# A change to a kernel

A Trainium2 kernel in Tile. Each change is traced through the code before it is run; then its result is given, and at the end why.

## The inputs

From the reference program:

~~~python
D_MODEL = 1024
BATCH = 1
SEQ = 256
DEPTH = 2
CONV_WIDTH = D_MODEL // 2
CONV_HEADS = 8
CONV_K = 3
POOL_WIDTH = D_MODEL // 2
POOL_WINDOWS = (2, 4, 8, 16)
POOL_GROUPS = len(POOL_WINDOWS)
POOL_GROUP_DIM = POOL_WIDTH // POOL_GROUPS
MIX_WIDTH = CONV_WIDTH + POOL_WIDTH
IN_COLS = 4 * CONV_WIDTH + 2 * POOL_WIDTH
NORM_EPS = 1e-6
N_MIXERS = 4
HEAD_DIM = 64
Q_BLOCK = 128
D_FF = 2816
EPS = 1e-6
NEG = -1e30
FORCE = 1e9
NSA_HQ = 16
NSA_HKV = 4
CMP_BLOCK = 32
CMP_STRIDE = 16
CMP_HIDDEN = 256
SEL_BLOCK = 64
SEL_TOPK = 16
NSA_WINDOW = 512
NSA_IN = NSA_HQ * HEAD_DIM + 6 * NSA_HKV * HEAD_DIM + 3 * NSA_HQ
DIFF_H = 8
DIFF_IN = 3 * DIFF_H * 2 * HEAD_DIM
GDN_H = 8
GDN_DK = 128
GDN_DV = 128
GDN_CONV = 4
GDN_CHUNK = 64
GDN_QKV = GDN_H * (2 * GDN_DK + GDN_DV)
GDN_IN = GDN_QKV + 2 * GDN_H + GDN_H * GDN_DV
SWA_HQ = 16
SWA_HKV = 4
SWA_WINDOW = 128
SWA_IN = (SWA_HQ + 2 * SWA_HKV) * HEAD_DIM
f32 = jnp.float32
_drawn_inputs = setup_inputs
def setup_inputs(seed=0):
    out = dict(first_inputs(seed))
    for name, value in second_inputs(seed + 1).items():
        if name != "x":
            out[name + "_2"] = value
    return out
def setup_inputs(seed=0):
    import zlib
    import numpy as np
    out = dict(_drawn_inputs(seed))
    spreads = {}
    factors = {'g_post': 2.785,
     'ffn1_norm_2': 5.364,
     'mix_norm_2': 3.338,
     'ffn2_norm_2': 6.351,
     'nsa_q_norm_2': 8.0,
     'nsa_k_norm_2': 8.0,
     'nsa_cmp_pos_2': 8.0,
     'diff_q_norm_2': 5.885,
     'diff_k_norm_2': 7.162,
     'diff_subln_2': 7.621}
    for name, (base, spread) in spreads.items():
        noise = np.random.default_rng([zlib.crc32(name.encode()), seed]).standard_normal(out[name].shape)
        drawn = base * np.exp(spread * noise) if base else spread * noise
        out[name] = __import__('jax').numpy.asarray(drawn.astype(out[name].dtype))
    for name, factor in factors.items():
        out[name] = (out[name] * factor).astype(out[name].dtype)
    return out
~~~

## The kernel

This version passes the check below. Parts that the changes do not touch are left out, as marked.

~~~python
import math
from contextlib import ExitStack
import numpy as np
import concourse.bass as bass
import concourse.tile as tile
from concourse import mybir
from concourse._compat import with_exitstack
F32 = mybir.dt.float32
F32R = mybir.dt.float32r
I32 = mybir.dt.int32
AF = mybir.ActivationFunctionType
ALU = mybir.AluOpType
AX = mybir.AxisListType
T = 256
# ... lines 15 to 17 left out
NFF = DFF // 128
# ... lines 19 to 24 left out
NSLOPE = [2.0 ** (-8.0 * i / 16) for i in range(1, 17)]
DSLOPE = [2.0 ** (-8.0 * i / 8) for i in range(1, 9)]
LAM_INIT = 0.8 - 0.6 * math.exp(-0.3)
RING_RAW, RING_HI, RING_LO = 4, 3, 3
CW = 2048
NKM = 6
GAP_WIN = 2
KMAN = 0
DTAIL = ((0, 2), (1, 2), (2, 2), (3, 2), (0, 3), (1, 3), (2, 3), (3, 3))
DPREP = (7, 11, 13)
DORD = (("dqk", 0), ("dv", 0), ("dqk", 1), ("dqk", 2), ("dqk", 3), ("dv", 1))
DNORM = ((0, 1, 3, 5, 6),
         (0, 0, 2, 5, 6),
         (0, 0, 1, 4, 5),
         (0, 0, 1, 6, 6))
DSEQ = ("S0", "M0", "S1", "X0", "M1", "G0", "X1", "T0", "G1", "T1", "V0", "V1", "N1", "N2", "N3", "O")
DAT = ((15, 16, 16, 18, 18, 18, 18, 18, 18, 19, 19, 20, 22, 22, 26, 26),
       (30, 30, 31, 31, 32, 32, 32, 32, 32, 34, 34, 34, 35, 37, 38, 39),
# ... lines 43 to 48 stand in the diff
          ("gap", 0): [(1, 4, 1), (1, 5, 1), (1, 6, 1), (1, 7, 1)]}
ADA_PE = [(l, j) for v in ADA_AT.values() for l, j, pe in v if pe]
URG = 300
RS_A, RS_B, RS_C = 0.3755206278511626, -3.334403276049452, 4.9973733441164345
class Layout:
    def __init__(self):
        self.cols = {}
        self.n = 0
    def add(self, name, n):
        self.cols[name] = (self.n, n)
        self.n += n
CL = Layout()
for _n, _w in (("ident", 128), ("ones", 128), ("nbias", 384),
               ("cbias", 30), ("valid", 2), ("invalid", 2), ("corr", 64), ("nsl", 32), ("nsl4", 32), ("invs", 16), ("invd", 32)):
    CL.add(_n, _w)
PL = Layout()
for _n, _w in (("g_pre", 16), ("b_ada", 48), ("g_post", 16), ("ccol", 8), ("w_conv", 24), ("pool_scale", 8),
               ("ffn1", 16), ("mix", 16), ("ffn2", 16), ("kn0", 1), ("kn12", 2), ("qn", 1), ("dqn", 1), ("dkn", 1), ("subln", 1), ("pos", 32),
# ... lines 67 to 69 left out
def weave(prep, post):
    hi, lo = prep
    n, m = len(lo), len(post)
    out = list(hi)
    i = j = 0
    while i < n or j < m:
        if j < m and (i >= n or j * n <= i * m):
            out.append(post[j])
            j += 1
        else:
            out.append(lo[i])
            i += 1
    return out
class Stream:
    def __init__(self, nc, pool):
        self.nc, self.pool = nc, pool
        self.src, self.raw, self.hl, self.done = [], [], [], []
# ... lines 87 to 89 left out
    def add(self, ap, cols, split=True):
        self.src.append((ap, cols, split))
        self.raw.append(None)
        self.hl.append(None)
        self.done.append(False)
# ... lines 95 to 99 left out
            t = self.pool.tile([128, CW], F32, tag="raw", name=f"raw{i}", bufs=RING_RAW)
# ... lines 101 to 108 left out
    def ahead(self, i, n):
        while n and i + 1 < len(self.src):
            i += 1
            n -= self.src[i][2]
        return i
    def prep(self, upto):
        nc = self.nc
        hi, lo = [], []
        while self.npd <= min(upto, len(self.src) - 1):
# ... lines 118 to 122 left out
            def alloc(i=i):
                h = self.pool.tile([128, CW], F32R, tag="hi", name=f"hi{i}", bufs=RING_HI)
                l = self.pool.tile([128, CW], F32R, tag="lo", name=f"lo{i}", bufs=RING_LO)
                self.hl[i] = (h, l)
            npiece = 2 if cols >= 512 else 1
            w = cols // npiece
            for p in range(npiece):
                def fh(i=i, p=p, w=w, alloc=alloc):
                    if p == 0:
                        alloc()
                    sl = slice(p * w, (p + 1) * w)
                    nc.scalar.copy(self.hl[i][0][:, sl], self.raw[i][:, sl])
                def fl(i=i, p=p, w=w, last=(p == npiece - 1)):
                    h, l = self.hl[i]
                    sl = slice(p * w, (p + 1) * w)
                    nc.vector.tensor_tensor(l[:, sl], self.raw[i][:, sl], h[:, sl].bitcast(F32), op=ALU.subtract)
                    if last:
                        self.finish(i)
                hi.append(fh)
                lo.append(fl)
        return hi, lo
PHASES = ("first", 0, "nsa", 1, 2, "diff", 3)
@with_exitstack
def body(ctx: ExitStack, tc, d, out, phases=PHASES):
    nc = tc.nc
    V, A, PE = nc.vector, nc.scalar, nc.tensor
    sb = ctx.enter_context(tc.tile_pool(name="sb", bufs=1))
    ps = ctx.enter_context(tc.tile_pool(name="ps", bufs=1, space=bass.MemoryType.PSUM))
    st = Stream(nc, sb)
    def mm(o, lhsT, rhs, start, stop):
        PE.matmul(o, lhsT, rhs, start=start, stop=stop, skip_group_check=True)
    def mm3(o, wh, wl, ah, al, start, stop):
        mm(o, wh, ah, start, False)
        mm(o, wh, al, False, False)
        mm(o, wl, ah, False, stop)
    def t512(name, dt=F32):
        return sb.tile([128, 512], dt, tag="t512", name=name, bufs=8)
    def t256(name):
        return sb.tile([128, 256], F32, tag="t256", name=name, bufs=4)
    def tiny(name, n):
        return sb.tile([128, 64], F32, tag="tiny", name=name, bufs=12)[:, :n]
    def pmm(name):
        return ps.tile([128, 512], F32, tag="mm", name=name, bufs=4)
    def p_s(name):
        return ps.tile([128, 512], F32, tag="s", name=name, bufs=2)
    def p_pt(name):
        return ps.tile([128, 512], F32, tag="pt", name=name, bufs=1)
    def p_o(name):
        return ps.tile([128, 512], F32, tag="o", name=name, bufs=1)
    cst = sb.tile([128, CL.n], F32, name="cst")
    par = sb.tile([128, PL.n], F32, name="par")
    x = sb.tile([128, KD, T], F32, name="x")
    xhl = sb.tile([128, KD, 2, T], F32R, name="xhl")
    xh, xl = xhl[:, :, 0, :], xhl[:, :, 1, :]
    S2 = sb.tile([128, 512], F32, name="S2")
    rB = sb.tile([128, T], F32, name="rB")
    def C(name):
        o, n = CL.cols[name]
        return cst[:, o:o + n]
    def P(name):
        o, n = PL.cols[name]
        return par[:, o:o + n]
    regA = sb.tile([128, NFF * T], F32, tag="regA", name="regA0")
# ... lines 186 to 189 left out
    regB = sb.tile([128, NFF * T], F32R, tag="regB", name="regB0")
# ... lines 191 to 198 left out
    sid = {}
    def add(key, ap, cols, split=True):
        sid[key] = st.add(ap, cols, split)
    def add_first():
# ... lines 203 to 205 left out
        for nm, lo, hi in (("win", NKM, 12), ("wout", 0, 4), ("gap", 0, 1)):
            for j in range(lo, hi):
                if nm != "gap":
                    add((nm, 0, j), d[nm][0, j], 2048)
# ... lines 210 to 212 left out
                for l, i, pe in ADA_AT.get((nm, j), ()):
# ... lines 214 to 220 left out
    def add_ffn(n):
        for j in range(NFF):
            add(("fin", n, j), d["fin"][n, j], 2048)
        for j in range(4):
            for q, (k0, k1) in enumerate(FK):
                add(("fout", n, j, q), d["fout"][n, j, :, k0 * 256:k1 * 256], (k1 - k0) * 256)
    FK = ((0, 8), (8, 15), (15, 22))
    def add_nsa():
        for nm in ("kc", "vc"):
            add((nm,), d["n_" + nm], 2048)
        for nm in ("nk", "gt", "w1", "nq0", "w1b", "nv", "nq1"):
            if nm[:2] == "w1":
                o = 2 * (nm == "w1b")
                for i in range(o, o + 2):
                    add(("w1", i), d["n_w1"][i], 2048, False)
            elif nm == "gt":
                add(("gt",), d["n_gt"], 8 * 128)
            else:
                for i in range(2):
                    add((nm, i), d[nm][i], 2048)
# ... lines 241 to 244 left out
        for nm, g in DORD:
# ... lines 246 to 258 left out
    state = {"pend": [], "done": False}
    LA = 2
    def run(quanta, pre=(), bg=()):
        for f in pre:
            f()
        n, m, e = len(quanta), len(bg), 0
        for i, q in enumerate(quanta):
            q()
            while e < (i + 1) * m // n:
                bg[e]()
                e += 1
        while e < m:
            bg[e]()
            e += 1
# ... lines 273 to 277 left out
    def in_order(on):
        if on:
            state["man"] = tc.manual_schedule(engines=MAN)
            state["man"].__enter__()
        elif state.get("man"):
            state.pop("man").__exit__(None, None, None)
    def step(key, quanta, post, pre=(), extra_bg=(), keep=False):
        i = sid[key] if key is not None else None
        preps = st.prep(st.ahead(i, LA)) if i is not None else ([], [])
        pend = list(state["pend"])
# ... lines 288 to 290 left out
    def pair_quanta(pt, key, ah, al, ks, koff=0, first=True, last=True, order="j", per=4):
        seq = []
        if order == "j":
            seq = [(j, k) for j in range(2) for k in ks]
        else:
            seq = [(j, k) for k in ks for j in range(2)]
        out = []
        for a in range(0, len(seq), per):
            def f(a=a):
                h, l = st.hl[sid[key]]
                for n in range(a, min(a + per, len(seq))):
                    j, k = seq[n]
                    w = slice(k * 256 + j * 128, k * 256 + (j + 1) * 128)
                    if order == "j":
                        s_ = first and k == ks[0]
                    else:
                        s_ = first and n == 0
                    mm3(pt[:, j * 256:(j + 1) * 256], h[:, w], l[:, w], ah(k + koff), al(k + koff),
                        s_, last and k == ks[-1])
            out.append(f)
        return out
    def wide_quanta(pts, key, ab, ks, koff=0, first=True, last=True, order="j", per=4):
        seq = [(j, k) for j in range(2) for k in ks] if order == "j" else [(j, k) for k in ks for j in range(2)]
        out = []
        for a in range(0, len(seq), per):
            def f(a=a):
                h, l = st.hl[sid[key]]
                for j, k in seq[a:a + per]:
                    w = slice(k * 256 + j * 128, k * 256 + (j + 1) * 128)
                    both = ab(k + koff)
                    mm(pts[j], h[:, w], both, first and k == ks[0], False)
                    mm(pts[j][:, 0:256], l[:, w], both[:, 0:256], False, last and k == ks[-1])
# ... lines 323 to 330 left out
        V.tensor_tensor(a, y, y, op=ALU.mult)
        V.tensor_tensor(b, a, v, op=ALU.mult)
        V.scalar_tensor_tensor(a, b, RS_B, b, op0=ALU.add, op1=ALU.mult)
        V.scalar_tensor_tensor(y, a, RS_C, y, op0=ALU.add, op1=ALU.mult)
        V.tensor_tensor(a, y, y, op=ALU.mult)
# ... lines 336 to 338 left out
    def stats(halves, given=None):
# ... lines 340 to 387 left out
    def first():
# ... lines 389 to 414 left out
                def f():
                    r = st.raw[sid["ada", l, j]]
                    V.tensor_tensor_reduce(out=scr, in0=r[:, i * 1024:(i + 1) * 1024], in1=cact, scale=1.0, scalar=0.0,
                                           op0=ALU.mult, op1=ALU.add, accum_out=mod[:, l, 2 * j + i:2 * j + i + 1])
                    if i == 1:
                        st.finish(sid["ada", l, j])
                        ada_fin(l, j, mod[:, l, 2 * j:2 * j + 2])
# ... lines 422 to 425 left out
            def f():
                c["t"] = t256("hx")
                V.scalar_tensor_tensor(c["t"], x[:, k, :], G1[:, l, k:k + 1], rB, op0=ALU.mult, op1=ALU.mult)
                A.activation(xh[:, k, :], c["t"], AF.Identity, bias=SH[:, l, k:k + 1])
# ... lines 430 to 433 left out
        pp = [sb.tile([128, 384], F32, name=f"pp{i}", tag="P", bufs=5)[:, 0:16 + T] for i in range(2)]
# ... lines 435 to 442 left out
        def post_pool(pt, l, g):
            cell = {}
            def a():
# ... lines 446 to 453 left out
                s_ = 1
# ... lines 455 to 546 left out
        def y_quanta(pv, l, m):
            half, part = m % 2, 1 - m // 2
            seq = [(t_, i) for t_ in range(2) for i in range(4)]
            if m < 3:
                seq = [(t_, i) for i in range(4) for t_ in range(2)]
            out_ = []
            for a0 in range(0, 8, 2):
                def f(a0=a0):
                    h, lo = st.hl[sid["wout", l, m]]
                    for t_, i in seq[a0:a0 + 2]:
                        k = part * 4 + i
                        tsl = slice(k * 256 + t_ * 128, k * 256 + (t_ + 1) * 128)
                        w = slice(i * 512, (i + 1) * 512)
                        mm(pv[t_], yh[:, tsl], h[:, w], k == 4, False)
                        mm(pv[t_], yl[:, tsl], h[:, w], False, False)
                        mm(pv[t_], yh[:, tsl], lo[:, w], False, k == 3)
# ... lines 563 to 566 left out
            def f():
                r = st.raw[sid["ada", l, j]]
                p = cell["p"] = bank("ad")
                for k in range(8):
                    g = k % 3
                    mm(p[g * 32:(g + 1) * 32, 0:256], cst_c[:, k, :], r[:, k * 256:(k + 1) * 256], k < 3, k > 4)
                t_ = cell["t"] = t256("adr")
                A.copy(t_[0:96], p[0:96, 0:256])
                st.finish(sid["ada", l, j])
# ... lines 576 to 581 left out
        def ada_at(nm, j):
            fs = []
# ... lines 584 to 598 left out
        hi, lo = st.prep(sid["wk", 0])
# ... lines 600 to 604 left out
                def f(i=i):
                    h, l = st.hl[sid["wk", k]]
                    for j in range(2):
                        w = slice(i * 256 + j * 128, i * 256 + (j + 1) * 128)
                        mm3(kpt[i][:, j * 256:(j + 1) * 256], h[:, w], l[:, w], X_H(k), X_L(k), k == 0 and j == 0, k == 7)
# ... lines 610 to 617 left out
        for l in range(2):
# ... lines 619 to 634 left out
            for j in range(NKM if l == 0 else 0, 12):
# ... lines 636 to 643 left out
                post = win_post(pt, j)
# ... lines 645 to 672 left out
    def boundary():
        pend = state["pend"]
        cut = len(pend) - 3
        state["pend"] = []
        return pend[:cut], pend[cut:]
    def ffn(n, gnext, final=False):
        half = NFF // 2
        gab = [sb.tile([128, half, 2, T], F32R, tag=f"reg{r}", name=f"g{r}{n}") for r in "AB"]
        gg = lambda k: gab[k // half][:, k % half]
        def post_in(pt, j):
# ... lines 683 to 691 left out
            def b():
                s_ = t256("si")
# ... lines 694 to 703 left out
        for j in range(NFF):
            key = ("fin", n, j)
            pt = [pmm("fin"), pmm("fin")]
            pre, late = (), []
            if j == 0:
                pre, late = boundary()
# ... lines 710 to 755 left out
    def tok_quanta(pv, key, half, ahead=False):
        seq = [(t_, i) for t_ in range(2) for i in range(4)]
        if ahead:
            seq = [(t_, i) for i in range(4) for t_ in range(2)]
        out_ = []
        for a0 in range(0, 8, 2):
            def f(a0=a0):
                h, l = st.hl[sid[key]]
                for t_, i in seq[a0:a0 + 2]:
                    k = half * 4 + i
                    tsl = slice(t_ * 128, (t_ + 1) * 128)
                    w = slice(i * 512, (i + 1) * 512)
                    mm(pv[t_], xh[:, k, tsl], h[:, w], k == 0, False)
                    mm(pv[t_], xl[:, k, tsl], h[:, w], False, False)
                    mm(pv[t_], xh[:, k, tsl], l[:, w], False, k == 7)
            out_.append(f)
        return out_
    def norm_tok(pv, mul, dst, nm):
# ... lines 774 to 792 left out
            def f():
                p = p_pt(nm + "T")
                for j in range(2):
                    for t_ in range(2):
                        PE.transpose(p[:, j * 256 + t_ * 128:j * 256 + (t_ + 1) * 128],
                                     cell["qn"][t_][:, (2 * n + j) * 128:(2 * n + j + 1) * 128], C("ident"))
                dst[n](p)
            return f
        return [a, b, c, e(0), e(1)]
    def tr_unit(u, bank=None):
        def f():
            p = p_pt("PT") if bank is None else bank
            for i in range(3):
                PE.transpose(p[:, i * 128:(i + 1) * 128], u["s"][:, i * 128:(i + 1) * 128], C("ident"))
            s_ = sb.tile([128, 384], F32, tag="PT", name="PTs", bufs=3)
            A.copy(s_, p[:, 0:384])
            u["pt"] = s_
        return f
    def pipeline(units, lag_x=1, lag_t=2, lag_v=3):
        n = len(units)
        slots = []
        for s_ in range(n + lag_v):
            sl = []
            if s_ < n:
                sl += [units[s_]["S"], units[s_]["M"], units[s_]["X"]]
            if 0 <= s_ - lag_x < n:
                sl += [units[s_ - lag_x]["G"]]
            if 0 <= s_ - lag_t < n:
                sl += [units[s_ - lag_t]["T"]]
            if 0 <= s_ - lag_v < n:
                sl += [units[s_ - lag_v]["V"]]
            slots.append([f for f in sl if f is not None])
        return slots
    def post_res(pt, j, gnext):
        def a():
            xx = x[:, 2 * j:2 * j + 2, :].rearrange("p k t -> p (k t)")
            V.tensor_tensor(xx, pt, xx, op=ALU.add)
        return [a] + post_x(j, gnext)
    def out_proj(key, oh, ol, gnext, plan):
        pts = [None] * 4
        def oq(j, ch):
            def part(k):
                def f():
                    if pts[j] is None:
                        pts[j] = pmm(f"op{j}")
                    h, l = st.hl[sid[key, ch]]
                    kk = 2 * ch + k
                    o = slice(kk * 256, (kk + 1) * 256)
                    for m in range(2):
                        w = slice(k * 768 + (2 * j + m) * 128, k * 768 + (2 * j + m + 1) * 128)
                        mm3(pts[j][:, m * 256:(m + 1) * 256], h[:, w], l[:, w], oh[:, o], ol[:, o],
                            kk == 0 and m == 0, kk == 7)
                return f
            def last(k):
                def f():
                    if pts[3] is None:
                        pts[3] = pmm("op3")
                    h, l = st.hl[sid[key, 4]]
                    o = slice(k * 256, (k + 1) * 256)
                    for m in range(2):
                        w = slice(k * 256 + m * 128, k * 256 + (m + 1) * 128)
                        mm3(pts[3][:, m * 256:(m + 1) * 256], h[:, w], l[:, w], oh[:, o], ol[:, o], k == 0 and m == 0, k == 7)
                return f
            return [last(2 * ch), last(2 * ch + 1)] if j == 3 else [part(0), part(1)]
        def res(j):
            return [lambda i=i: post_res(pts[j], j, gnext)[i]() for i in range(4)]
        for qs, upto, bg, post in plan:
            pend, state["pend"] = state["pend"], []
            hi, lo = st.prep(st.ahead(sid[key, 1], upto)) if upto else ([], [])
            qs = [q for j, ch in qs for q in oq(j, ch)]
            run(qs, (), weave((hi, lo), pend + [urgent(f) for f in bg]))
            state["pend"] = [f for j in post for f in res(j)]
        state["pend"] = state["pend"] + stats(2)
    def nsa():
        ra = sb.tile([128, NFF * T], F32, tag="regA", name="nsaA")
        rb = sb.tile([128, NFF * T], F32R, tag="regB", name="nsaB")
        oh, ol = rb[:, 0:2048], rb[:, 2048:4096]
# ... lines 870 to 882 left out
        def init():
            V.tensor_scalar(gk0, P("kn0"), P("qn"), 0.125, op0=ALU.mult, op1=ALU.mult)
            V.tensor_scalar(gq, P("kn12"), P("qn"), 0.125, op0=ALU.mult, op1=ALU.mult)
# ... lines 886 to 890 left out
        def post_c(pt, pi):
            def a():
                rv = rB[:, None, :]
                lo = c2[pi][0:64].rearrange("p (a b) t -> p a b t", b=2)
                hi = c2[pi][64:128].rearrange("p (a b) t -> p a b t", b=2)
                V.tensor_tensor(lo[:, :, 0, 1:257], two(pt)[0:64], rv[0:64].to_broadcast([64, 2, T]), op=ALU.mult)
                V.tensor_tensor(hi[:, :, 1, 0:256], two(pt)[64:128], rv[64:128].to_broadcast([64, 2, T]), op=ALU.mult)
                nc.gpsimd.dma_start(hi[:, :, 0, 0:256], lo[:, :, 0, 1:257])
                nc.gpsimd.dma_start(lo[:, :, 1, 1:257], hi[:, :, 1, 0:256])
            return [a]
        def fill_kcp(half):
            def f():
                kp = []
                for pi in range(2):
                    t_ = t512("kcp")
                    nc.gpsimd.memset(t_[:, 480:484], 0.0)
                    src = c2[pi][:, :, 1:257].rearrange("p h (n j two) -> p two j h n", two=2, j=8)[:, 0]
                    dst = t_[:, 0:480].rearrange("p (i h n) -> p i h n", i=8, h=4)
                    pos = P("pos")[:, pi * 16 + half * 8:pi * 16 + half * 8 + 8]
                    for h in range(4):
                        V.tensor_tensor(dst[:, :, h], src[:, :, h, half:half + 15],
                                        pos[:, :, None].to_broadcast([128, 8, 15]), op=ALU.add)
                    kp.append(t_)
                cell["kcp", half] = kp
            return f
        def w1_q(half):
            out_ = []
            for a0 in range(0, 8, 2):
                def f(a0=a0):
                    if half == 0 and a0 == 0:
                        cell["hid"] = p_s("hid")
                    for i in (a0, a0 + 1):
                        for pi in range(2):
                            r = st.raw[sid["w1", 2 * half + pi]]
                            mm(cell["hid"][pi * 64:(pi + 1) * 64, 0:256], cell["kcp", half][pi][:, i * 60:i * 60 + 64],
                               r[:, i * 256:(i + 1) * 256], half == 0 and i == 0, half == 1 and i == 7)
                    if a0 == 6:
                        st.finish(sid["w1", 2 * half])
                        st.finish(sid["w1", 2 * half + 1])
                out_.append(f)
# ... lines 931 to 941 left out
        def hid_t():
            p = p_s("hidT")
            for f_ in range(2):
                PE.transpose(p[:, f_ * 128:(f_ + 1) * 128], cell["g"][:, f_ * 128:(f_ + 1) * 128], C("ident"))
# ... lines 946 to 948 left out
        def ktilde_a():
            p = p_s("kt")
            for f_ in range(2):
                mm(p[:, 0:64], P("w2k")[:, f_ * 128:(f_ + 1) * 128], hk[:, f_], f_ == 0, f_ == 1)
# ... lines 953 to 958 left out
            for f_ in range(2):
                mm(p[:, 0:64], hv[:, f_].rearrange("p h n -> p (h n)"), P("w2v")[:, f_ * 64:(f_ + 1) * 64],
# ... lines 961 to 963 left out
        def ktilde_b():
            p = p_s("ksn")
            mm(p[:, 0:60], C("ones")[0:64, :], cell["ksq"][0:64, :], True, True)
            v, y, a_, b_ = (t256(n_)[:, 0:60] for n_ in ("kv", "ky", "ka", "kb"))
            V.tensor_scalar(v, p[:, 0:60], 1.0 / 64, EPS, op0=ALU.mult, op1=ALU.add)
            rsqrt(y, v, (a_, b_))
            for n_ in range(2):
                pa = slice(n_ * 64, n_ * 64 + 64)
                hd = lambda t_: t_[pa].rearrange("p (i n c) -> p n i c", i=2, n=2)[:, n_]
                V.scalar_tensor_tensor(ksel[pa, :, 0:15], hd(cell["kk"]), gk0[pa], hd(y), op0=ALU.mult, op1=ALU.mult)
        pre, late = boundary()
        pt = pmm("kc")
        step(("kc",), pair_quanta(pt, ("kc",), X_H, X_L, range(8), order="k"), late + [init] + post_c(pt, 0), pre=pre)
        pt = pmm("vc")
        step(("vc",), pair_quanta(pt, ("vc",), X_H, X_L, range(8)), post_c(pt, 1) + [fill_kcp(0), fill_kcp(1)])
        def k_dst(b):
            def f(p):
                o = ksel[:, :, 16:272] if b == 0 else kwin
                A.activation(o, two(p), AF.Copy, scale=gq[:, b:b + 1])
            return f
        def q_dst(g):
            return lambda p: A.copy(qhat[g], p)
        def group(key, post, ahead=False, bg0=(), bg1=()):
            pv = [pmm(key + "0"), pmm(key + "1")]
            step((key, 0), tok_quanta(pv, (key, 0), 0, ahead), [], extra_bg=bg0)
            step((key, 1), tok_quanta(pv, (key, 1), 1), post(pv), extra_bg=bg1)
        def post_v(pv):
            def f():
                for t_ in range(2):
                    A.activation(vv[:, t_ * 512:(t_ + 1) * 512], pv[t_], AF.Copy, scale=tok["r"][:, t_:t_ + 1])
            return [f]
        def gt_q():
            p = p_s("gt")
            h, l = st.hl[sid["gt",]]
            for k in range(8):
                w = slice(k * 128, (k + 1) * 128)
                mm3(p[:, 0:256], h[:, w], l[:, w], X_H(k), X_L(k), k == 0, k == 7)
# ... lines 1001 to 1005 left out
        def post_gt2():
            p = p_s("gtT")
            for t_ in range(2):
                PE.transpose(p[:, t_ * 48:(t_ + 1) * 48], cell["gs"][0:48, t_ * 128:(t_ + 1) * 128],
                             C("ident")[0:48, 0:48])
            A.activation(gts, p[:, 0:96], AF.Tanh, scale=0.5)
            V.tensor_scalar(gts, gts, 0.5, 0.5, op0=ALU.mult, op1=ALU.add)
        dl = []
        def post_nk(pv):
            f = norm_tok(pv, None, [k_dst(0), k_dst(1)], "nk")
            dl.extend(f[3:])
            return f[:3]
        group("nk", post_nk)
        step(("gt",), [gt_q], [post_gt, post_gt2])
# ... lines 1020 to 1026 stand in the diff
        def cmp_units(g):
            u = {}
            def b(us):
                s_ = sb.tile([128, 128], F32, tag="ge", name="sc", bufs=3)[:, 0:120].rearrange(
                    "p (t h n) -> p t h n", t=2, h=4)
                s8 = s_.rearrange("p t h n -> p (t h) n")
                u["s8"] = s8
                return s_
            def b1():
                s8 = u["s8"]
                mx = tiny("cmx", 8)
                V.tensor_reduce(mx, s8, axis=AX.X, op=ALU.max)
                V.tensor_scalar(mx, mx, CLAMP, None, op0=ALU.max)
                V.tensor_tensor(s8, s8, mx[:, :, None].to_broadcast([128, 8, 15]), op=ALU.subtract)
                sl = C("nsl")[:, g * 8:(g + 1) * 8]
                V.tensor_tensor(s8, s8, sl[:, :, None].to_broadcast([128, 8, 15]), op=ALU.mult)
                A.activation(s8, s8, AF.Exp)
            def b2():
# ... lines 1045 to 1048 left out
                V.tensor_tensor(lt, lt, C("invalid")[:, :, None].to_broadcast([128, 2, 4]), op=ALU.add)
# ... lines 1050 to 1052 left out
                V.tensor_tensor(rt, rt, C("valid")[:, :, None].to_broadcast([128, 2, 4]), op=ALU.mult)
# ... lines 1054 to 1056 left out
            def c():
                p = p_pt("pct")
                for t_ in range(2):
                    PE.transpose(p[:, t_ * 128:(t_ + 1) * 128], pcp[g % 2][:, t_ * 128:(t_ + 1) * 128], C("ident"))
                s_ = sb.tile([128, 384], F32, tag="PT", name="PCs", bufs=3)
                V.tensor_copy(s_[:, 0:256], p[:, 0:256])
                u["pt"] = s_
# ... lines 1064 to 1066 left out
            return b, b1, b2, c, e
        def pair_unit(g, i, b, cmp_b):
            us = [{}, {}]
            slopes = [NSLOPE[(2 * i + n) * 4 + g] for n in range(2)]
            W = (slice(0, 128), slice(128, 384))
            c0 = 16 if b == 0 else 0
            WS = ((0, 128 + c0), (128 + c0, 384 + 2 * c0))
            kk = ksel if b == 0 else kwin
            qo = i * 256
            def S():
                for u in us:
                    u["p"] = p_s("S")
                for t_, (s0, s1) in enumerate(WS):
                    for n, u in enumerate(us):
                        pa = slice(n * 64, n * 64 + 64)
                        mm(u["p"][:, s0:s1], qhat[g][pa, qo + t_ * 128:qo + (t_ + 1) * 128],
                           kk[pa, i, 0:s1 - s0], True, True)
            def M():
                mx = tiny("mx", 4)
                nb = C("nbias")
                if b == 0:
                    if i == 0:
                        cell["sc", g] = cmp_b(us)
                    cb = C("cbias").rearrange("p (t n) -> p t n", t=2)
                    for n, u in enumerate(us):
                        V.tensor_tensor(cell["sc", g][:, :, 2 * i + n],
                                        u["p"][:, 0:288].rearrange("p (t n) -> p t n", t=2)[:, :, 0:15], cb, op=ALU.add)
                for n, u in enumerate(us):
                    u["s"] = sb.tile([128, 384], F32, tag="P", name="P", bufs=5)
                    for t_, w in enumerate(W):
                        ws = slice(WS[t_][0] + c0, WS[t_][1])
# ... lines 1098 to 1100 left out
                nm_ = tiny("nm", 4)
                o = (g * 2 + i) * 4
                V.tensor_tensor(nm_, mx, C("nsl4")[:, o:o + 4], op=ALU.mult)
                us[0]["nm"] = nm_
            def X():
                l = tiny("l", 4)
                for n, u in enumerate(us):
                    for t_, w in enumerate(W):
                        q = 2 * n + t_
                        A.activation(u["s"][:, w], u["s"][:, w], AF.Exp, bias=us[0]["nm"][:, q:q + 1],
                                     scale=slopes[n], accum_out=l[:, q:q + 1])
                us[0]["l"] = l
            def G():
                rc = tiny("rc", 4)
                V.reciprocal(rc, us[0]["l"])
                rv = rc.rearrange("p (n t) -> p n t", n=2)
                gv = gts.rearrange("p (t kv g b) -> p kv t g b", t=2, kv=4, g=4)[:, 2 * i:2 * i + 2, :, g, 1 + b]
                V.tensor_tensor(rv, rv, gv, op=ALU.mult)
                for n, u in enumerate(us):
                    for t_, w in enumerate(W):
                        V.tensor_scalar(u["s"][:, w], u["s"][:, w], rc[:, 2 * n + t_:2 * n + t_ + 1], None, op0=ALU.mult)
            def Tr():
                if "ptb" not in cell:
                    cell["ptb"] = pmm("ptb")
# ... lines 1125 to 1131 stand in the diff
                for kb in range(2):
                    for n, u in enumerate(us):
# ... lines 1134 to 1140 stand in the diff
                w = slice(g * 512, (g + 1) * 512)
                A.copy(oh[:, w], obank[g])
# ... lines 1143 to 1173 stand in the diff
        oh, ol = rb[:, 0:2048], rb[:, 2048:4096]
        vv = ra[:, 0:2048]
        hat = [ra[:, 2048 + (g % 3) * 1024:2048 + (g % 3 + 1) * 1024] for g in range(4)]
        gk = sb.tile([128, 1], F32, name="gk")
        nlam = sb.tile([128, 1], F32, name="nlam")
        gsub = sb.tile([128, 1], F32, name="gsub")
        def init():
            V.tensor_scalar(gk, P("dkn"), P("dqn"), 0.125, op0=ALU.mult, op1=ALU.mult)
            lm = P("lam").rearrange("p (a b c) -> p a b c", a=2, b=2)
            pr = t256("lamp")[:, 0:128].rearrange("p (a c) -> p a c", a=2)
            V.tensor_tensor(pr, lm[:, :, 0], lm[:, :, 1], op=ALU.mult)
            ls = tiny("ls", 2)
            V.tensor_reduce(ls, pr, axis=AX.X, op=ALU.add)
            A.activation(ls, ls, AF.Exp)
            V.tensor_tensor(nlam, ls[:, 1:2], ls[:, 0:1], op=ALU.subtract)
            V.tensor_scalar(nlam, nlam, -LAM_INIT, None, op0=ALU.add)
            V.tensor_scalar(gsub, P("subln"), 1.0 - LAM_INIT, None, op0=ALU.mult)
        W = (slice(0, 128), slice(128, 384))
        def post_v(pv, vh):
            def f():
                for t_ in range(2):
                    A.activation(vv[:, t_ * 1024 + vh * 512:t_ * 1024 + (vh + 1) * 512], pv[t_], AF.Copy,
                                 scale=tok["r"][:, t_:t_ + 1])
            return f
# ... lines 1198 to 1200 left out
        def heads(i):
            c = {"s": [None, None]}
            def S(n):
                def f():
                    ps_ = [p_s("S"), p_s("S")]
                    for t_, w in enumerate(W):
                        for u in range(2):
                            pa = slice(u * 64, u * 64 + 64)
                            mm(ps_[u][:, w], hat[i][pa, n * 256 + t_ * 128:n * 256 + (t_ + 1) * 128],
                               hat[i][pa, 512 + n * 256:512 + n * 256 + (t_ + 1) * 128], True, True)
                    c["p", n] = ps_
                return f
            def M(n):
                def f():
                    if n == 0:
                        c["mx"], c["nm"], c["l"] = tiny("mx", 8), tiny("nm", 8), tiny("l", 8)
                    c["s"][n] = []
                    for u in range(2):
                        t = sb.tile([128, 384], F32, tag="P", name="P", bufs=5)
                        c["s"][n].append(t)
                        for t_, w in enumerate(W):
                            q = n * 4 + u * 2 + t_
                            V.tensor_tensor_reduce(out=t[:, w], in0=c["p", n][u][:, w], in1=C("nbias")[:, w], scale=1.0,
                                                   scalar=-3e38, op0=ALU.add, op1=ALU.max, accum_out=c["mx"][:, q:q + 1])
                    w = slice(n * 4, n * 4 + 4)
                    V.tensor_scalar(c["nm"][:, w], c["mx"][:, w], -DSLOPE[2 * i + n], None, op0=ALU.mult)
                return f
            def X(n):
                def f():
                    for u in range(2):
                        for t_, w in enumerate(W):
                            q = n * 4 + u * 2 + t_
                            A.activation(c["s"][n][u][:, w], c["s"][n][u][:, w], AF.Exp, bias=c["nm"][:, q:q + 1],
                                         scale=DSLOPE[2 * i + n], accum_out=c["l"][:, q:q + 1])
                return f
            def G(n):
                def f():
                    if n == 0:
                        c["rc"], c["ra"] = tiny("rc", 8), tiny("rat", 4)
                    w = slice(n * 4, n * 4 + 4)
                    V.reciprocal(c["rc"][:, w], c["l"][:, w])
                    ra = c["ra"][:, n * 2:n * 2 + 2]
                    V.scalar_tensor_tensor(ra, c["l"][:, n * 4:n * 4 + 2], nlam, c["rc"][:, n * 4 + 2:n * 4 + 4],
                                           op0=ALU.mult, op1=ALU.mult)
                    s0, s1 = c["s"][n]
                    for t_, w in enumerate(W):
                        V.scalar_tensor_tensor(s0[:, w], s1[:, w], ra[:, t_:t_ + 1], s0[:, w], op0=ALU.mult, op1=ALU.add)
                return f
            def Tr(n):
                def f():
                    p = p_pt("PT")
                    for j in range(3):
                        PE.transpose(p[:, j * 128:(j + 1) * 128], c["s"][n][0][:, j * 128:(j + 1) * 128], C("ident"))
                    c["pt", n] = sb.tile([128, 384], F32, tag="PT", name="PTs", bufs=3)
                    A.copy(c["pt", n], p[:, 0:384])
                return f
            def Av(n):
                def f():
                    if n == 0:
                        c["o"] = p_o("dO")
                    p, o, pt_ = c["o"], n * 256, c["pt", n]
                    v = lambda kb: vv[:, kb * 1024 + (2 * i + n) * 128:kb * 1024 + (2 * i + n + 1) * 128]
                    mm(p[:, o:o + 128], pt_[:, 0:128], v(0), n == 0, True)
                    mm(p[:, o + 128:o + 256], pt_[:, 128:256], v(0), False, False)
                    mm(p[:, o + 128:o + 256], pt_[:, 256:384], v(1), False, True)
                return f
            def N1():
                c["ss"] = tiny("sv", 4)
                sq = t512("dsq")
                for q in range(4):
                    w = slice(q * 128, (q + 1) * 128)
# ... lines 1272 to 1282 left out
            def N3():
                o = c["os"] = t512("dOs")
                for q in range(4):
                    w = slice(q * 128, (q + 1) * 128)
                    A.activation(o[:, w], c["o"][:, w], AF.Copy, scale=c["f"][:, q:q + 1])
            def O():
                p = p_pt("OT")
                for q in range(4):
                    w = slice(q * 128, (q + 1) * 128)
                    PE.transpose(p[:, w], c["os"][:, w], C("ident"))
                w = slice(i * 512, (i + 1) * 512)
                A.activation(oh[:, w], p, AF.Copy, scale=gsub)
                V.scalar_tensor_tensor(ol[:, w], p, gsub, oh[:, w].bitcast(F32), op0=ALU.mult, op1=ALU.subtract)
            return {"S0": S(0), "S1": S(1), "M0": M(0), "M1": M(1), "X0": X(0), "X1": X(1), "G0": G(0), "G1": G(1),
                    "T0": Tr(0), "T1": Tr(1), "V0": Av(0), "V1": Av(1), "N1": N1, "N2": N2, "N3": N3, "O": O}
        slots = {}
        def at(s_, f):
            slots.setdefault(s_, []).append(f)
        pre, late = boundary()
        hd = [heads(i) for i in range(4)]
        for n, f in zip((2, 3, 4, 6), late + [init]):
            at(n, f)
# ... lines 1305 to 1307 left out
        for nm, g in DORD:
            pv = [pmm(nm + "0"), pmm(nm + "1")]
            for half in range(2):
                key = (nm, g, half) if nm == "dqk" else (nm, 2 * g + half)
                hi, lo = st.prep(st.ahead(sid[key], LA))
                qs = tok_quanta(pv, key, half, nm == "dqk" and g == 0 and half == 0)
                for j, q in enumerate(qs):
                    q()
                    for f in hi[j::4]:
                        f()
                    for f in slots.get(n, ()):
                        f()
                    for f in (lo[j // 2:j // 2 + 1] if j % 2 else ()):
                        f()
                    n += 1
            if nm == "dv":
                slots.setdefault(n, []).insert(0, post_v(pv, g))
            else:
                norm = norm_tok(pv, C("invd")[:, g * 8:(g + 1) * 8], qk_dst(g), f"d{g}")
                for f, o in zip(norm, DNORM[g]):
                    at(n + o, f)
                for k, o in zip(DSEQ, DAT[g]):
                    at(o, hd[g][k])
        O_H = lambda k: oh[:, k * 256:(k + 1) * 256]
        O_L = lambda k: ol[:, k * 256:(k + 1) * 256]
        pts = [None] * 4
        def oq(j, ch):
            def f():
                if pts[j] is None:
                    pts[j] = pmm(f"op{j}")
                h, l = st.hl[sid["do", ch]]
                for k in range(2):
                    for m in range(2):
                        w = slice(k * 1024 + (2 * j + m) * 128, k * 1024 + (2 * j + m + 1) * 128)
                        kk = 2 * ch + k
                        mm3(pts[j][:, m * 256:(m + 1) * 256], h[:, w], l[:, w], O_H(kk), O_L(kk),
                            kk == 0 and m == 0, kk == 7)
            return f
        plan = [(j, ch) for jj in (0, 2) for ch in (0, 1) for j in (jj, jj + 1)] + list(DTAIL)
        hi, lo = st.prep(sid["do", 2])
        sqs = []
        for m, (j, ch) in enumerate(plan):
            oq(j, ch)()
            if m in DPREP:
                h_, l_ = st.prep(st.ahead(sid["do", 2], DPREP.index(m) + 1))
                hi, lo = hi + h_, lo + l_
            if hi:
                hi.pop(0)()
            for f in slots.get(n, ()):
                f()
            if lo:
                lo.pop(0)()
            n += 1
            if ch == 3:
                ps_ = post_res(pts[j], j, P("ffn2")[:, 8:16])
                if j < 3:
                    slots.setdefault(n, []).extend(ps_[:-1])
                    sqs.append(ps_[-1])
# ... lines 1366 to 1398 left out
def _consts():
# ... lines 1400 to 1403 left out
    c["invs"] = np.tile(np.array([1.0 / NSLOPE[kv * 4 + g] for g in range(4) for kv in range(4)]), (128, 1))
# ... lines 1405 to 1411 left out
    for t0, c0, n in ((0, 0, 128), (128, 128, 256)):
# ... lines 1413 to 1474 left out
    for nm, o in (("kc", 1024), ("vc", 1280)):
# ... lines 1476 to 1513 left out
~~~

## The check

Each version is built for the chip and then run in the instruction-level simulator with its race detector on. The run must end, and the outputs must be finite and agree with the reference within bounds. A version can fail by a data race, a semaphore race, a deadlock, NaN or inf, wrong values, a read of memory that it has not written, or a refusal by the build. The simulator fills memory that was never written with NaN and refuses most reads of bytes that still belong to an earlier tile. Tile gives a tile its slot at its first write; tiles of one tag take their slots in the order in which the code first writes them, while other ready work may be reordered; a deadlock over slots is found when the kernel is built.

## Change 1, to the kernel above

~~~diff
--- before.py
+++ after.py
@@ -43,6 +43,11 @@
        (38, 38, 39, 39, 39, 39, 41, 41, 41, 45, 49, 49, 50, 53, 54, 54),
        (47, 47, 48, 48, 49, 49, 49, 50, 49, 52, 54, 54, 57, 58, 58, 58))
 ET = mybir.EngineType
+NPROD = (3, 3, 2, 3, 3, 2, 0, 2, 1, 0, 0, 2, 1, 0, 0, 2, 1, 2, 1)
+NEARLY = (0, 0, 1, 1)
+NNORM = (5, 5, 6, 6, 7)
+NVPOST = 2
+NSPLIT = (2, 3, 4, 0, 0, 0)
 MAN = {ET.PE, ET.DVE, ET.Activation}
 ADA_AT = {("win", 6): [(0, 8, 1)], ("win", 7): [(0, 9, 0)], ("win", 8): [(0, 10, 0)], ("win", 10): [(0, 11, 0), (1, 0, 1)],
           ("wout", 0): [(1, 1, 0), (1, 2, 0)], ("wout", 3): [(1, 3, 0)],
@@ -1020,7 +1025,6 @@
         step(("w1", 1), w1_q(0), dl)
         group("nq0", lambda pv: norm_tok(pv, C("invs")[:, 0:8], [q_dst(0), q_dst(1)], "nq0"))
         step(("w1", 3), w1_q(1), [gelu, hid_t, ktilde_a, ktilde_b])
-        group("nv", post_v)
         obank = {}
         def gate_view(g, b):
             return gts.rearrange("p (t kv g b) -> p t kv g b", t=2, kv=4, g=4)[:, :, :, g, b]
@@ -1125,7 +1129,7 @@
                 for u, bank in zip(us, (None, cell["ptb"])):
                     tr_unit(u, bank)()
             def Av():
-                if i == 0 and b == 0:
+                if i == 0 and b == 1:
                     obank[g] = p_o("O")
                 o = obank[g]
                 vo = b * 256 + i * 128
@@ -1134,7 +1138,7 @@
                         mm(o[n * 64:(n + 1) * 64, i * 256 + kb * 128:(i + 1) * 256],
                            vv[:, kb * 512 + vo + n * 64:kb * 512 + vo + (n + 1) * 64],
                            u["pt"][:, 0:256] if kb == 0 else u["pt"][:, 256:384],
-                           i == 0 and b == 0 and kb == 0, kb == 1)
+                           i == 0 and b == 1 and kb == 0, kb == 1)
             return {"S": S, "M": M, "X": X, "G": G, "T": Tr, "V": Av}
         def evac(g):
             def f():
@@ -1143,31 +1147,93 @@
                 V.tensor_tensor(ol[:, w], obank[g], oh[:, w].bitcast(F32), op=ALU.subtract)
             return f
         cmps = [cmp_units(g) for g in range(4)]
-        units = [pair_unit(g, i, b, cmps[g][0]) for g in range(4) for b in range(2) for i in range(2)]
-        slots = pipeline(units, 1, 2, 3)
-        seq = {g: [] for g in range(4)}
-        mark = {}
-        for s_, sl in enumerate(slots):
-            g, r = s_ // 4, s_ % 4
-            lst = seq[min(g, 3)]
-            lst += sl
-            if g < 4 and r == 1:
-                lst.append(cmps[g][1])
-            elif g < 4 and r == 2:
-                lst += [cmps[g][2], cmps[g][3]]
-            if r == 2 and g >= 1:
-                lst += [cmps[g - 1][4], evac(g - 1)]
-                mark.setdefault(g, len(lst))
-        group("nq1", lambda pv: norm_tok(pv, C("invs")[:, 8:16], [q_dst(2), q_dst(3)], "nq1"),
-              bg0=seq[0][:len(seq[0]) // 2], bg1=seq[0][len(seq[0]) // 2:])
-        pend_, state["pend"] = state["pend"], []
-        run([], (), weave(([], pend_), seq[1]))
-        cut = mark[3]
-        c_ = range(3)
-        out_proj("no", oh, ol, P("ffn2")[:, 0:8],
-                 [([(j, 0) for j in c_], 1, seq[2], ()), ([(j, 1) for j in c_], 2, seq[3][:cut], ()),
-                  ([(j, 2) for j in c_], 3, seq[3][cut:], ()), ([(0, 3)], 0, (), (0,)), ([(1, 3)], 4, (), (1,)),
-                  ([(2, 3)], 0, (), (2,)), ([(3, ch) for ch in range(4)], 5, (), (3,))])
+        units = [pair_unit(g, i, b, cmps[g][0]) for g in range(4) for b in (1, 0) for i in range(2)]
+        prods = []
+        def quarters(fs, preps):
+            hi, lo = preps
+            for j, f in enumerate(fs):
+                prods.append((f, hi[j::len(fs)], lo[j::len(fs)]))
+        post = {}
+        for nm in ("nv", "nq1"):
+            pv = []
+            for half in range(2):
+                fs = tok_quanta(pv, (nm, half), half)
+                if half == 0:
+                    fs[0] = lambda f=fs[0], pv=pv, nm=nm: (pv.extend([pmm(nm + "0"), pmm(nm + "1")]), f())
+                quarters(fs, st.prep(st.ahead(sid[nm, half], LA)))
+            post[nm] = post_v(pv) if nm == "nv" else norm_tok(pv, C("invs")[:, 8:16], [q_dst(2), q_dst(3)], "nq1")
+        pts = [None] * 4
+        def oq(j, ch):
+            def f():
+                if pts[j] is None:
+                    pts[j] = pmm(f"op{j}")
+                h, l = st.hl[sid["no", 4 if j == 3 else ch]]
+                for k in (2 * ch, 2 * ch + 1):
+                    o = slice(k * 256, (k + 1) * 256)
+                    for m in range(2):
+                        c0 = k * 256 + m * 128 if j == 3 else (k % 2) * 768 + (2 * j + m) * 128
+                        mm3(pts[j][:, m * 256:(m + 1) * 256], h[:, c0:c0 + 128], l[:, c0:c0 + 128], oh[:, o], ol[:, o],
+                            k == 0 and m == 0, k == 7)
+            return f
+        for n, (ch, js) in enumerate(((0, (0, 1, 2)), (1, (0, 1, 2)), (2, (0, 1, 2)), (0, (3,)), (1, (3,)), (2, (3,)))):
+            quarters([oq(j, ch) for j in js], st.prep(sid["no", NSPLIT[n]]) if NSPLIT[n] else ([], []))
+        slots = {}
+        def at(n, *fs):
+            slots.setdefault(n, []).extend(fs)
+        early, state["pend"] = state["pend"], []
+        for n, f in zip(NEARLY, early):
+            at(n, f)
+        for n, f in zip(NNORM, post["nq1"]):
+            at(n, f)
+        at(NVPOST, *post["nv"])
+        for g in range(4):
+            b2, c = cmps[g][2:4]
+            at(4 * g + 4, b2)
+            at(4 * g + 5, c)
+        in_order(True)
+        n = 0
+        for s_ in range(len(units) + 3):
+            todo = prods[n:n + NPROD[s_]]
+            n += NPROD[s_]
+            if s_ >= 3:
+                units[s_ - 3]["V"]()
+                if s_ % 4 == 2:
+                    cmps[s_ // 4 - 1][4]()
+                    evac(s_ // 4 - 1)()
+            if 1 <= s_ <= len(units):
+                units[s_ - 1]["G"]()
+            if 2 <= s_ < len(units) + 2:
+                units[s_ - 2]["T"]()
+            lows = []
+            for f, hi, lo in todo:
+                f()
+                for q in hi:
+                    q()
+                lows += lo
+            for q in lows[:len(lows) // 2]:
+                q()
+            for f in slots.pop(s_, ()):
+                f()
+            if s_ < len(units):
+                for w in "SMX":
+                    units[s_][w]()
+                if s_ % 4 == 3:
+                    cmps[s_ // 4][1]()
+            for q in lows[len(lows) // 2:]:
+                q()
+        assert n == len(prods) and not slots, (n, len(prods), slots)
+        hi, lo = st.prep(st.ahead(sid["no", 4], 2))
+        tail = weave((hi, lo), [])
+        for j in range(4):
+            oq(j, 3)()
+            run([], tail[j::4])
+            if j < 3:
+                run([], state["pend"])
+            else:
+                late = state["pend"]
+            state["pend"] = post_res(pts[j], j, P("ffn2")[:, 0:8])
+        state["pend"] = late + state["pend"] + stats(2)
+        in_order(False)
     def diff():
         ra = sb.tile([128, NFF * T], F32, tag="regA", name="difA")
         rb = sb.tile([128, NFF * T], F32R, tag="regB", name="difB")
~~~

### Trace

1. The diff, hunk by hunk.
 - Constants `NPROD`, `NEARLY`, `NNORM`, `NVPOST`, `NSPLIT`: slot tables for the nsa loop.
 - `group("nv", post_v)` removed: it carried the pending `gelu, hid_t, ktilde_a, ktilde_b`, the splits and the two "mm" banks for nv.
 - `Av`: the bank `obank[g]` (tag "o") and its start flag move from b == 0 to b == 1.
 - Unit order becomes `for b in (1, 0)`. `pipeline` and `out_proj` give way to an explicit loop over 19 slots, with `in_order(True)` on PE, DVE and Activation. Tags touched include mm, s, pt, o, P, PT, hi, lo, raw, ge, tiny.

2. Do the counts meet the assert? `tok_quanta` gives 4 quanta, so nv and nq1 give 16. The projection gives 3+3+3+1+1+1 = 12. Total 28. Running sums of `NPROD`: 3, 6, 8, 11, 14, 16, 16, 18, 19, 19, 19, 21, 22, 22, 22, 24, 25, 27, 28, over 19 entries. `len(units) + 3` is 19. The largest slot key is 4·3+5 = 17, so `slots` ends empty. The assert holds.

3. Prods by slot: nv 0–7 in slots 0–2; nq1 8–15 in slots 3–5; ch0 16–18 in slots 7, 7, 8; ch1 19–21 in 11, 11, 12; ch2 22–24 in 15, 15, 16; j=3 25–27 in 17, 17, 18.

4. Are producers ahead of readers? `post_v` runs in slot 2 after prod 7; the first `V` is in slot 3. The norm starts in slot 5 after prods 14 and 15, and its transposes run in slots 6 and 7; qhat[2] is first read by unit 8 in slot 8, and qhat[3] by unit 12. `ktilde_b` runs in slot 1 and ksel is first read by unit 2 (b == 0) in slot 2. kwin comes from `dl`, run before `nq0`. The four early functions match the four entries of `NEARLY`. Each read follows its writer.

5. Does the compression branch still see both halves of its scores? Units 4g+2 and 4g+3 are now b == 0. i == 0 calls `cmp_b`, and b1 runs at `s_ % 4 == 3` after that unit's M. b2 is in 4g+4, c in 4g+5, e in 4g+6, for g = 3 in 16, 17 and 18. `cmps[g][2:4]` is b2, c, and index 4 is e. The order is sound.

6. Bank "o": unit 4g has b == 1, i == 0 and allocates at slot 4g+3. Its kb == 0 matmuls start both partition halves. i == 1 has no start and finds its columns' bits clear, so it overwrites, as the Trainium skill's PSUM page states; b == 0 then adds. `evac(g)` is in slot 4g+6, after V of unit 4g+3 and after e, and the next allocation is in slot 4g+7. One bank suffices.

7. Does in-order issue deadlock on tag "mm" (4 banks)? `ptb` is taken in slot 2 beside nv's two: three. nv's pair ends with `post_v` in slot 2, and nq1's pair comes in slot 3: three. The norm's reads of its pair are in lines left out; its transposes read `cell["qn"]`, filled by slot 6. pts[0] and pts[1] come in slot 7, pts[2] in slot 8: four with `ptb`. pts[3] comes with prod 25 in slot 17. Would that be a fifth? The last `T` is unit 15, run while `s_ < 18`, so in slot 17 and before `for f, hi, lo in todo`. Its copy is the last access to `ptb`, so a bank comes free.

8. Tag "s" (2): gelu reads hid and hid_t follows, both before S of unit 0. M reads both banks in the same slot, so the next slot's ktilde work and S find them free. Tag "pt" (1): the unit transpose, norm transpose and pct are each copied out at once.

9. Tag "P" (5): at M of unit s, unit s−2 was transposed earlier in that slot, leaving unit s−1's two plus two new, which is 4. Tag "PT" (3): V(s−3) frees two before T(s−2) takes two; c in slot 4g+5 takes a third. In slot 4g+6 V and e release all three before T. Exactly 3 are needed, which fits.

10. Hi and lo rings (3 each). nq1_0 is split at prods 0 and 1 while nv0 and nv1 live: 3. nq1_1 begins at prod 4, after nv0's last use at prod 3. no0 begins at prod 8, after nv1's last at 7. no1 begins at 12, after nq1_0's last at 11. no2 begins at 16, after nq1_1's last at 15. no3 begins at 19, after no0's last at 18. no4 begins at 22, after no1's last at 21. Lows finish within the slot and before their reader. In the tail `weave` gives four highs then four lows, so `tail[j::4]` holds one of each. The first weight after no4 takes no2's place (last use 24). The second begins in j == 2 after `oq(2,3)`, the last reader of no3, since j == 3 reads no4. No circular wait.

11. Raw ring (4): item i needs `finish(i-4)` traced first. nq1_0 needs w1 2, finished in w1_q(1); nq1_1 needs w1 3. The first weight after no4 needs no1, finished in slot 4, and the second needs no2, in slot 7. Fine. The load call itself is in lines left out.

12. Projection values: start is `k == 0 and m == 0`, stop is k == 7, and the column `(k % 2) * 768 + (2 * j + m) * 128` equals the old one, as does `k * 256 + m * 128` for j == 3. oh for ch = g is evacuated in slots 6, 10, 14, 18 and read from 7, 11, 15 and after the loop. These agree.

13. Late binding: `pv` is empty when `tok_quanta`, `post_v` and `norm_tok` are called. The first two index it only inside closures, and `fs[0]` extends the same list first. For `norm_tok` the printed inner function reads `cell["qn"]`; the lines that touch `pv` are left out, so nothing printed shows an early read.

14. Tail: `run([], tail[j::4])` passes the list as `pre`, which is executed, and the division by n is never reached. Post_res 0 and 1 run at j = 1 and 2. Post_res 2 goes to `late`, then post_res 3, then stats. `boundary()` leaves only the last three for later, so pts[2] and pts[3] are queued before the next phase's banks are taken.

15. Tiny: nm, l and rc live within one slot or until the next G, well under 12 by the printed uses. No new SBUF tile shape appears.

16. Weighing: no printed line gives a fault. The riskiest new access is the write of pts[3] as a fifth "mm" tile under fixed order, closed by unit 15's `T` preceding prod 25 in slot 17. The leftover doubt is the unseen body of `norm_tok` with an empty list, and the exact fit of the PT and hi rings. The forecast is a pass.

Verdict before the run: it passes the check (chance of passing: 80 in 100).

### Result

The version passed the check.

## Why change 1 passed

A near version deadlocked:

~~~text
DeadlockException: Deadlock detected!
Tile op3_5930 (needed by I-5931, InstMatmult from kernel.py::158) is waiting for a slot of tag 'mm' of pool 'ps' (bufs=4); all of that tag's slots are held by op0_5314, op1_5330, op2_5405, ptb_4980.
Tile raw116_6025 (needed by I-6026, InstDMACopy from kernel.py::106) is waiting for a slot of tag 'raw' of pool 'sb' (bufs=4); all of that tag's slots are held by raw112_5170, raw113_5403, raw114_5645, raw115_5886.
If the tiles on a line above must be live at the same time, raise bufs= for their tag or give some of them another tag.
  line 1575, in kernel: with _tile.TileContext(nc) as tc:
~~~

From that version to this one:

~~~diff
--- before.py
+++ after.py
@@ -1196,10 +1196,4 @@
             todo = prods[n:n + NPROD[s_]]
             n += NPROD[s_]
-            lows = []
-            for f, hi, lo in todo:
-                f()
-                for q in hi:
-                    q()
-                lows += lo
             if s_ >= 3:
                 units[s_ - 3]["V"]()
@@ -1211,4 +1205,10 @@
             if 2 <= s_ < len(units) + 2:
                 units[s_ - 2]["T"]()
+            lows = []
+            for f, hi, lo in todo:
+                f()
+                for q in hi:
+                    q()
+                lows += lo
             for q in lows[:len(lows) // 2]:
                 q()
~~~

The narrowest place is PSUM tag "mm", with `bufs=4`. From slot 8 it holds op0, op1, op2 and `cell["ptb"]`, so the bank for op3 exists only once ptb has had its last access. In slot 17 the code calls `units[s_ - 2]["T"]()` for unit 15, the last `T`, and only afterwards the `for f, hi, lo in todo` loop, whose first prod, 25, calls `pmm(f"op{j}")` for j == 3. The transposes and copy through ptb therefore stand ahead of the first op3 matmul in the code, and `in_order(True)` keeps the transposes ahead of it on PE.

The near version ran the `todo` loop above V, G and T. In slot 17 the op3 matmul then stood ahead of the transposes that must release ptb. Its message says exactly this: op3 waits for a slot of tag 'mm' held by op0, op1, op2 and ptb. The three op banks cannot free first either, since each still needs its ch 3 matmuls after the loop. The second line, raw116 waiting on raw112 to raw115, is likely a consequence of the stopped queues. The rule comes from the message and the code: under fixed order, the instructions on an engine that a tile's release needs must precede that engine's first write that needs its slot.

On a chip. No chip run of this version is shown, and a pass in the simulator leaves that open.

The trace in hindsight. The forecast was right. Step 7 decided it: unit 15's `T` in slot 17 precedes prod 25. The near run confirms its count of four banks held.
False: step 4, "kwin comes from `dl`, run before `nq0`". `dl` is the post argument of `step(("w1", 1), ...)`, so like the four functions the same step counts as `early` it is pending and runs beside the first half of nq0; that is still before unit 0.
Recounted and true: the `NPROD` sums to 28, the prod slots, PT at exactly 3, the hi ring order and the tail split.
Step 13 rested on left-out lines of `norm_tok`, step 11 on the unseen load call, and step 15 on printed uses only. The pass settles those doubts for the build and simulator.

To carry over. When a loop with a fixed engine order moves producer work relative to the stages that share its PSUM tag, list the tag's holders at each allocation and check that the last access to the one being replaced is issued before the new tile's first write.
